# A change to a kernel

A Trainium2 kernel in Tile. Each change is traced through the code before it is run; then its result is given, and at the end why.

## The inputs

From the reference program:

~~~python
D_MODEL = 1024
BATCH = 1
SEQ = 256
DEPTH = 1
D_MIX = D_MODEL
HEAD_DIM = 64
NSA_HEADS = 8
NSA_KV_HEADS = 2
NSA_WIDTH = NSA_HEADS * HEAD_DIM
KV_W = NSA_KV_HEADS * HEAD_DIM
CONV_GROUPS = 8
CONV_WIDTH = D_MIX - NSA_WIDTH
CONV_K = 3
CMP_BLK = 32
CMP_STRIDE = 16
SEL_BLK = 64
SEL_TOPN = 8
WINDOW = 512
Q_BLK = 64
FORCE_SCORE = 1e4
REL_BUCKETS = 32
REL_MAX_DIST = 128
PEER_HEADS = 8
PEER_NKEYS = 128
PEER_EXPERTS = PEER_NKEYS * PEER_NKEYS
PEER_QDIM = 128
PEER_TOPK = 16
PEER_CHUNK = 128
EPS = 1e-6
IN_SIZES = (NSA_WIDTH, KV_W, KV_W, KV_W, KV_W, KV_W, KV_W, NSA_HEADS * 3,
            CONV_WIDTH, CONV_WIDTH, CONV_WIDTH)
IN_COLS = sum(IN_SIZES)
SPLIT_POINTS = tuple(int(v) for v in np.cumsum(IN_SIZES)[:-1])
ATT_HEADS = 8
ATT_HEAD_DIM = 128
ATT_WIDTH = ATT_HEADS * ATT_HEAD_DIM
MOBA_BLOCK = 256
MOBA_TOPK = 3
Q_CHUNK = 128
ROPE_THETA = 500000.0
ROPE_DIM = ATT_HEAD_DIM // 4
GDN_HEADS = 8
GDN_KDIM = 128
GDN_VDIM = 128
GDN_KWIDTH = GDN_HEADS * GDN_KDIM
def setup_inputs(seed=0):
    out = dict(first_inputs(seed))
    for name, value in second_inputs(seed + 1).items():
        if name != "x":
            out[name + "_2"] = value
    return out
def setup_inputs(seed=0):
    import zlib
    import numpy as np
    out = dict(_drawn_inputs(seed))
    spreads = {}
    factors = {'ln_ffn_g': 2.837, 'cmp_pe_k': 8.0, 'norm_attn_g': 3.153, 'norm_conv_g': 3.226}
    for name, (base, spread) in spreads.items():
        noise = np.random.default_rng([zlib.crc32(name.encode()), seed]).standard_normal(out[name].shape)
        drawn = base * np.exp(spread * noise) if base else spread * noise
        out[name] = __import__('jax').numpy.asarray(drawn.astype(out[name].dtype))
    for name, factor in factors.items():
        out[name] = (out[name] * factor).astype(out[name].dtype)
    return out
~~~

## The kernel

This version passes the check below. Parts that the changes do not touch are left out, as marked.

~~~python
import numpy as np
from contextlib import ExitStack
import concourse.bass as bass
import concourse.tile as tile
from concourse import mybir
from concourse._compat import with_exitstack
F32 = mybir.dt.float32
F32R = mybir.dt.float32r
F16 = mybir.dt.float16
I32 = mybir.dt.int32
U32 = mybir.dt.uint32
AF = mybir.ActivationFunctionType
ALU = mybir.AluOpType
AX = mybir.AxisListType
PSUM = bass.MemoryType.PSUM
EPS = 1e-6
NEG = -1e30
class Loads:
    def __init__(self, eng, pool, order, ahead, tag):
        self.eng, self.pool, self.order, self.n, self.tag = eng, pool, order, ahead, tag
        self.loaded = self.used = 0
        self.t = {}
    def fill(self):
        while self.loaded < min(self.used + self.n, len(self.order)):
# ... lines 25 to 28 left out
    def next(self):
        self.fill()
        t = self.t.pop(self.used)
        self.used += 1
        return t
class Splits:
    def __init__(self, nc, loads, pool, ahead):
        self.nc, self.loads, self.pool, self.n = nc, loads, pool, ahead
        self.eng = nc.vector
        self.cut = self.used = 0
        self.hl = {}
        self.part = None
    def upper(self, n=3):
        if self.part is None and self.cut < min(self.used + n, len(self.loads.order)):
            t = self.loads.next()
            h = self.pool.tile([128, 1024], F32R, tag="wh", name="wh")
            self.nc.scalar.copy(h, t)
            self.part = t, h
    def fill(self, n=None):
        n = self.n if n is None else n
        while self.cut < min(self.used + n, len(self.loads.order)):
            self.upper(n)
            t, h = self.part
            l = self.pool.tile([128, 1024], F32R, tag="wl", name="wl")
            self.eng.tensor_tensor(l, t, h.bitcast(F32), op=ALU.subtract)
# ... lines 54 to 57 left out
    def take(self, n):
        self.fill(n)
        r = [self.hl.pop(self.used + i) for i in range(n)]
        self.used += n
        return r
    def next(self):
        self.fill(1)
        r = self.hl.pop(self.used)
        self.used += 1
        self.fill()
        return r
class Robin:
    def __init__(self, width):
        self.active, self.queue, self.width = [], [], width
    def add(self, gen):
        self.queue.append(gen)
    def step(self):
        if self.queue and len(self.active) < self.width:
            self.active.append(self.queue.pop(0))
        for g in list(self.active):
            try:
                next(g)
            except StopIteration:
                self.active.remove(g)
        return bool(self.active or self.queue)
    def drain(self):
        while self.step():
            pass
# ... lines 86 to 93 stand in the diff
@with_exitstack
def tile_block(ctx, tc, a, VEC, out):
    nc = tc.nc
    V, S, P, T = nc.vector, nc.scalar, nc.gpsimd, nc.tensor
    ctx.enter_context(tc.manual_schedule())
    const = ctx.enter_context(tc.tile_pool(reuse_waits="tile", name="const", bufs=1))
    raw = ctx.enter_context(tc.tile_pool(reuse_waits="tile", name="raw", bufs=4))
    spl = ctx.enter_context(tc.tile_pool(reuse_waits="tile", name="spl", bufs=3))
    act = ctx.enter_context(tc.tile_pool(reuse_waits="tile", name="act", bufs=1))
    mmp = ctx.enter_context(tc.tile_pool(reuse_waits="tile", name="mmp", bufs=2, space=PSUM))
    xT = act.tile([128, 8, 256], F32, name="xT")
    vec = const.tile([128, a["vec"].shape[1]], F32, name="vec")
    blobs = {"vec": vec}
    def vc(name, i=0, n=None):
        b, o, w = VEC[name]
        return blobs[b][:, o + i:o + i + (w - i if n is None else n)]
    cn = vc
    ones = const.tile([128, 128], F32, name="ones")
    epst = const.tile([128, 1], F32, name="epst")
    V.memset(ones, 1.0)
    V.memset(epst, EPS)
    hH = act.tile([128, 8, 256], F32R, name="hH")
    hL = act.tile([128, 8, 256], F32R, name="hL")
    modT = const.tile([128, 48], F32, name="modT")
# ... lines 118 to 120 left out
    nsa = ph1.enter_context(tc.tile_pool(reuse_waits="tile", name="nsa", bufs=1))
    n2 = ph1.enter_context(tc.tile_pool(reuse_waits="tile", name="n2", bufs=2))
    mp = ExitStack()
    modp = mp.enter_context(tc.tile_pool(reuse_waits="tile", name="modp", bufs=1))
    modr = mp.enter_context(tc.tile_pool(reuse_waits="tile", name="modr", bufs=6))
    crow = modp.tile([1, 1024], F32, name="crow")
    nc.sync.dma_start(crow, a["c"])
    nc.sync.dma_start(xT, a["xT"])
# ... lines 129 to 132 left out
    m1 = Loads(nc.sync, modr, [a["wmod"][i] for i in ordr], 6, "mod")
    m1.fill()
    cb_ = modp.tile([128, 1024], F32, name="cb_")
    for i in range(2):
        ps = mmp.tile([128, 512], F32, tag="mm", name="cps_")
        T.matmul(ps, lhsT=ones[0:1], rhs=crow[:, 512 * i:512 * i + 512], start=True, stop=True)
        S.activation(cb_[:, 512 * i:512 * i + 512], ps, AF.Silu)
    def rstd_bc(parts, n, name, pool=n2):
        ps = mmp.tile([128, 256], F32, tag="mm", name="ss")
        for i, sq in enumerate(parts):
            T.matmul(ps, lhsT=ones, rhs=sq, start=(i == 0), stop=(i == len(parts) - 1))
        r = pool.tile([128, 256], F32, tag=name, name=name)
        S.activation(r, ps, AF.Sqrt, bias=epst, scale=1.0 / n)
# ... lines 146 to 151 stand in the diff
        m1.fill()
    A1 = const.tile([128, 8], F32, name="A1")
# ... lines 154 to 160 stand in the diff
    bias = nsa.tile([128, 8, 256], F32, name="bias")
    S.activation(sq, xT, AF.Square)
    V.tensor_scalar(b1p, vc("bmod", 8, 8), 1.0, None, op0=ALU.add)
    rs = rstd_bc([sq[:, k] for k in range(8)], 1024, "rs")
    for k in range(8):
        P.tensor_tensor(xr[:, k], xT[:, k], rs, op=ALU.mult)
    ws.eng = P
    for k in range(8):
        mod_col()
        V.tensor_scalar(A1[:, k:k + 1], modT[:, 8 + k:9 + k], b1p[:, k:k + 1], vc("lnmix", k, 1), op0=ALU.add, op1=ALU.mult)
        mod_col()
        V.tensor_tensor(modT[:, k:k + 1], modT[:, k:k + 1], vc("bmod", k, 1), op=ALU.add)
        t = n2.tile([128, 256], F32, tag="aff", name="aff")
        V.tensor_scalar(t, xr[:, k], A1[:, k:k + 1], modT[:, k:k + 1], op0=ALU.mult, op1=ALU.add)
        S.copy(hH[:, k], t)
        (V if k == 7 else P).tensor_tensor(hL[:, k], t, hH[:, k].bitcast(F32), op=ALU.subtract)
        if k in (1, 3):
            w1.n += 1
# ... lines 179 to 201 stand in the diff
    qT = nsa.tile([128, 4, 256], F32, name="qT")
    vN = nsa.tile([128, 2, 256], F32, name="vN")
    gT = nsa.tile([24, 256], F32, name="gT")
    gN = nsa.tile([128, 2, 24], F32, name="gN")
    zc = nsa.tile([128, 4, 258], F32, name="zc")
    V.memset(zc, 0.0)
    oc = nsa.tile([128, 4, 256], F32, name="oc")
    oa = nsa.tile([128, 4, 256], F32, name="oa")
# ... lines 210 to 216 stand in the diff
        yield "kc"
        S.copy(kall[:, 256:512], unit_T())
        yield
        ps = [px.tile([128, 256], F32, tag=t, name="pv", bufs=1) for t in ("s1", "s0")]
        for u in range(2):
            H, L = ws.next()
            for tt in range(2):
                s = slice(128 * tt, 128 * tt + 128)
                for kk in range(4):
                    k = 4 * u + kk
                    cs = slice(256 * kk, 256 * kk + 256)
                    T.matmul(ps[tt], lhsT=hH[:, k, s], rhs=H[:, cs], start=(k == 0), stop=False)
                    T.matmul(ps[tt], lhsT=hH[:, k, s], rhs=L[:, cs], start=False, stop=False)
                    T.matmul(ps[tt], lhsT=hL[:, k, s], rhs=H[:, cs], start=False, stop=(k == 7))
            yield
        for tt in range(2):
            S.copy(vN[:, tt], ps[tt])
        S.activation(gT, unit_T()[0:24], AF.Tanh, scale=0.5)
        yield
        for tt in range(2):
            pt = px.tile([128, 24], F32, tag="t", name="pg")
            T.transpose(pt, gT[:, 128 * tt:128 * tt + 128], cn("ident")[0:24, 0:24])
            V.tensor_scalar(gN[:, tt], pt, 0.5, 0.5, op0=ALU.mult, op1=ALU.add)
        for m in range(4):
            S.activation(qT[:, m], unit_T(), AF.Copy, scale=0.125)
            yield "q" if m == 3 else None
        for i in range(4):
            ccs = n2.tile([128, 256], F32, tag="cc", name="cc")
            S.copy(ccs, unit_T())
            yield
            V.tensor_tensor(zc[:, i, 2:258], unit_T(), ccs, op=ALU.mult)
            yield
            y = n2.tile([128, 256], F32, tag="y", name="y")
            w = lambda j: vc("convw", 3 * i + j, 1)
# ... lines 251 to 253 left out
            V.tensor_tensor(oc[:, i], unit_T(), y, op=ALU.mult)
            yield
    kcmp = kall[:, 512:528]
    PcT = nsa.tile([128, 2, 128], F32, name="PcT")
    Vbd = nsa.tile([128, 4, 128], F32, name="Vbd")
    vrep = nsa.tile([16, 128], F32, name="vrep")
    V.memset(vrep, 0.0)
    def compress():
        for i, (w2, pe) in enumerate((("wk2", "pek"), ("wv2", "pev"))):
            blk = n2.tile([128, 32, 15], F32, tag="blk", name="blk")
            src = kcT[:, i]
            win = bass.AP(tensor=src.tensor, offset=src.offset, ap=[src.ap[0], [1, 32], [16, 15]])
            V.tensor_tensor(blk, win, vc(pe).unsqueeze(2).to_broadcast([128, 32, 15]), op=ALU.add)
            yield
            ps = [px.tile([128, 16], F32, tag=t, name="cps") for t in ("t", "o")]
            for l in range(32):
                for g in range(2):
                    T.matmul(ps[g][64 * g:64 * g + 64, 0:15], lhsT=cw1[64 * g:64 * g + 64, i, l], rhs=blk[64 * g:64 * g + 64, l],
                             start=(l == 0), stop=(l == 31))
                if l % 8 == 7:
                    yield
            gl = n2.tile([128, 16], F32, tag="gl", name="gl")
            for g in range(2):
                S.activation(gl[64 * g:64 * g + 64, 0:15], ps[g][64 * g:64 * g + 64, 0:15], AF.Gelu_apprx_tanh)
            yield
            if i == 0:
                p2 = px.tile([128, 16], F32, tag="t", name="cp2")
                T.matmul(p2[:, 0:15], lhsT=vc(w2), rhs=gl[:, 0:15], start=True, stop=True)
                yield
                V.tensor_copy(kcmp[:, 0:15], p2[:, 0:15])
            else:
                p2 = px.tile([16, 128], F32, tag="t", name="cp3")
                T.matmul(p2[0:15], lhsT=gl[:, 0:15], rhs=vc(w2), start=True, stop=True)
                yield
                V.tensor_copy(vrep[0:15], p2[0:15])
                p3 = px.tile([128, 128], F32, tag="t", name="cp4")
                T.matmul(p3, lhsT=cn("rep")[0:16], rhs=vrep, start=True, stop=True)
                yield
                V.tensor_tensor(Vbd, cn("hm").rearrange("p (m c) -> p m c", m=4), p3.unsqueeze(1).to_broadcast([128, 4, 128]), op=ALU.mult)
    def cmp_attn():
        for tt in range(2):
            ps = [px.tile([128, 4, 16], F32, tag="t", name="sc") for _ in range(2)]
            for h in range(8):
                p0 = 64 * (h // 4)
                T.matmul(ps[h // 4][:, h % 4], lhsT=qT[p0:p0 + 64, h % 4, 128 * tt:128 * tt + 128], rhs=kcmp[p0:p0 + 64],
                         start=True, stop=True)
            yield
            e = n2.tile([128, 8, 16], F32, tag="ce", name="ce")
            m = n2.tile([128, 8, 1], F32, tag="cm", name="cm")
            for g in range(2):
                V.tensor_tensor(e[:, 4 * g:4 * g + 4], ps[g], vc("cbias", 128 * tt + 64 * g, 64).rearrange("p (h n) -> p h n", h=4), op=ALU.add)
            V.tensor_reduce(m, e, axis=AX.X, op=ALU.max)
            V.tensor_tensor(e, e, m.to_broadcast([128, 8, 16]), op=ALU.subtract)
            S.activation(e, e, AF.Exp)
            yield
            V.tensor_reduce(m, e, axis=AX.X, op=ALU.add)
            V.reciprocal(m, m)
            V.scalar_tensor_tensor(m, gN[:, tt].rearrange("p (h b) -> p h b", b=3)[:, :, 0:1], cn("rowm")[:, tt:tt + 1], m, ALU.mult, ALU.mult)
            V.tensor_tensor(e, e, m.to_broadcast([128, 8, 16]), op=ALU.mult)
            pt = px.tile([128, 128], F32, tag="t", name="ct")
            T.transpose(pt, e.rearrange("p h n -> p (h n)"), cn("ident"))
            yield
            S.copy(PcT[:, tt], pt)
    ops = {}
    def head(h):
        m, g = h % 4, h // 4
        p0 = 64 * g
        s1 = px.tile([128, 512], F32, tag="s1", name="s1", bufs=1)
        s0 = px.tile([128, 256], F32, tag="s0", name="s0", bufs=1)
        ks = kall[p0:p0 + 64, 0:512]
        T.matmul(s1, lhsT=qT[p0:p0 + 64, m, 128:256], rhs=ks, start=True, stop=True)
        T.matmul(s0, lhsT=qT[p0:p0 + 64, m, 0:128], rhs=ks.rearrange("p (b k) -> p b k", b=2)[:, :, 0:128], start=True, stop=True)
        yield
        e1 = n2.tile([128, 2, 256], F32, tag="e1", name="e1")
        e0 = n2.tile([128, 2, 128], F32, tag="e0", name="e0")
        mx = n2.tile([128, 4], F32, tag="mx", name="mx")
        sm = n2.tile([128, 4], F32, tag="sm", name="sm")
        for b in range(2):
            V.tensor_tensor_reduce(e0[:, b], s0[:, 128 * b:128 * b + 128], bias[:, h, 128:256], 1.0, NEG, ALU.add, ALU.max, mx[:, b:b + 1])
            V.tensor_tensor_reduce(e1[:, b], s1[:, 256 * b:256 * b + 256], bias[:, h], 1.0, NEG, ALU.add, ALU.max, mx[:, 2 + b:3 + b])
        V.tensor_scalar(mx, mx, -1.0, None, op0=ALU.mult)
        yield
        for b in range(2):
            S.activation(e0[:, b], e0[:, b], AF.Exp, bias=mx[:, b:b + 1], accum_out=sm[:, b:b + 1])
            S.activation(e1[:, b], e1[:, b], AF.Exp, bias=mx[:, 2 + b:3 + b], accum_out=sm[:, 2 + b:3 + b])
        yield
        V.reciprocal(sm, sm)
# ... lines 341 to 345 left out
        t0 = px.tile([128, 2, 256], F32, tag="t", name="t0")
        t1 = px.tile([128, 2, 128], F32, tag="t", name="t1")
# ... lines 348 to 352 left out
        p0t = n2.tile([128, 2, 256], F32, tag="p0", name="p0t")
        p1t = n2.tile([128, 2, 128], F32, tag="p1", name="p1t")
        S.copy(p0t, t0)
        V.tensor_copy(p1t, t1)
        yield
        if g == 0:
            ops[m] = px.tile([128, 256], F32, tag="o", name="ops")
            T.matmul(ops[m], lhsT=Vbd[:, m], rhs=PcT.rearrange("p t k -> p (t k)"), start=True, stop=False, skip_group_check=True)
        o = ops[m]
        for b in range(2):
            vs = lambda kt: vN[:, kt, 128 * b + 64 * g:128 * b + 64 * g + 64]
            last = (b == 1 and g == 1)
            T.matmul(o[p0:p0 + 64], lhsT=vs(0), rhs=p0t[:, b], start=False, stop=False, skip_group_check=True)
            T.matmul(o[p0:p0 + 64, 128:256], lhsT=vs(1), rhs=p1t[:, b], start=False, stop=last, skip_group_check=True)
# ... lines 367 to 372 stand in the diff
    for tag in proj():
# ... lines 374 to 422 stand in the diff
    NA = 29
    HALF = 64
    GS = 1024.0
    NA_SEG = [16 // (i + 1) for i in range(8)]
    SEG = [sum(NA_SEG[:i]) for i in range(9)]
    NC = SEG[8] + 8
    pe_ = ExitStack()
    ou = ExitStack()
    pk_p = pe_.enter_context(tc.tile_pool(reuse_waits="tile", name="pk_p", bufs=1))
    actp = pe_.enter_context(tc.tile_pool(reuse_waits="tile", name="actp", bufs=NA + 1))
# ... lines 433 to 445 left out
    pk = [actp.tile([128, 2, 128], F32, tag="act", name="pk") for _ in range(4)]
    qp = [actp.tile([128, 256], F32, tag="act", name="qp") for _ in range(8)]
# ... lines 448 to 452 left out
    for half in range(2):
        j0 = half * HALF
        ahead = NA if half else HALF
        seq += [("u", j0 + j) for j in range(ahead)]
        seq.append(("g", half))
        for j in range(HALF):
            seq.append(("v", j0 + j))
            if ahead + j < HALF:
# ... lines 461 to 467 stand in the diff
    def scores(tt):
        ts_ = slice(128 * tt, 128 * tt + 128)
        for p in range(2):
            for hh in range(2):
                ps = rps.tile([128, 4, 128], F32, tag=f"sc{p}{hh}", name="rsc")
                for h4 in range(4):
                    h = 4 * hh + h4
                    T.matmul(ps[:, h4], lhsT=qp[h][64 * p:64 * p + 64, ts_], rhs=pk[h // 2][64 * p:64 * p + 64, h % 2], start=True, stop=True)
                    scs[tt, h, p] = ps[:, h4]
    def top16(chains, n):
        wks = [rp2.tile([128, n], F32, tag="wk", name="wk") for _ in chains]
# ... lines 479 to 488 left out
    def routing(tt):
# ... lines 490 to 503 left out
        for dst, src in ((cs, v16), (ce, xf)):
            for i in range(8):
                n = NA_SEG[i]
                V.tensor_tensor(dst[:, :, SEG[i]:SEG[i] + n], src[:, :, 1, 0:n], src[:, :, 0, i:i + 1].to_broadcast([128, 8, n]), op=ALU.add)
            V.tensor_tensor(dst[:, :, SEG[8]:NC], src[:, :, 0, 8:16], src[:, :, 1, 0:1].to_broadcast([128, 8, 8]), op=ALU.add)
# ... lines 509 to 518 left out
        V.tensor_tensor(gt, tv, tv[:, :, 0:1].to_broadcast([128, 8, 16]), op=ALU.subtract)
# ... lines 520 to 522 left out
        for h in range(8):
# ... lines 524 to 526 left out
            P.tensor_tensor(eq, eq, ce[:, h].unsqueeze(1).to_broadcast([128, 16, NC]), op=ALU.mult)
            if h == 0:
                S.activation(gt, gt, AF.Exp)
            eqs.append(eq)
# ... lines 531 to 534 left out
        V.tensor_reduce(sm, gt, axis=AX.X, op=ALU.add)
        V.reciprocal(sm, sm)
        V.tensor_tensor(gt, gt, sm.to_broadcast([128, 8, 16]), op=ALU.mult)
# ... lines 538 to 553 left out
        V.tensor_scalar(r1, pg, GS, None, op0=ALU.mult)
        V.tensor_copy(gB[:, 0, ts_], r1)
        V.tensor_tensor(gB[:, 1, ts_], r1, gB[:, 0, ts_], op=ALU.subtract)
        yield 1.0, 0.0
    def gates(half, tt):
        built = made = None
        for b in range(18):
            if made is not None:
                S.activation(G[:, :, made[1]:made[1] + 8], made[0].rearrange("p t j -> p j t"), AF.Copy, scale=1.0 / GS)
                made = None
            if built is not None:
# ... lines 565 to 570 left out
            if b < 16:
# ... lines 572 to 577 left out
                V.tensor_tensor(B8, iota2[:, HALF * half:HALF * half + HALF].unsqueeze(1).to_broadcast([128, 4, HALF, 2]), bc(iT[:, 1], HALF), op=ALU.is_equal)
# ... lines 579 to 583 left out
    def aux0():
        scores(0)
        yield 0.1, 0.0
        for tt in range(2):
            yield from routing(tt)
            yield from gates(0, tt)
    def aux1():
        for tt in range(2):
            yield from gates(1, tt)
# ... lines 593 to 597 left out
    def parts(j):
        w = wgt.pop(j)
        wh = wp2.tile([128, 256], F32R, tag="whh", name="whh")
        wl = wp2.tile([128, 256], F32R, tag="wll", name="wll")
        S.copy(wh, w)
        V.tensor_tensor(wl, w, wh.bitcast(F32), op=ALU.subtract)
        wts[j] = (wh, wl)
    clk = dict(pe=0.0, dve=0.0, pool=0.0)
    state = dict(aux=aux0())
    def run_aux():
        while state["aux"] is not None and clk["dve"] < clk["pe"] + SLACK:
            c = next(state["aux"], None)
            if c is None:
                state["aux"] = None
                break
            now = clk["pe"]
# ... lines 614 to 620 stand in the diff
        now = clk["pe"]
        if state["aux"] is not None and max(clk["pool"], now) + 2.35 <= now + AHEAD:
            clk["pool"] = max(clk["pool"], now) + 2.35
            return P
        clk["dve"] = max(clk["dve"], now) + 1.14
        return V
    SLACK, AHEAD = 1.0, 4.0
    for kind, j in seq:
        if kind == "u":
# ... lines 630 to 636 stand in the diff
                nc.scalar.dma_start(dact[j - NA], t)
            else:
                t = actp.tile([128, 256], F32, tag="act", name="act")
                S.activation(t, ps, AF.Gelu_apprx_tanh)
                acts[j] = t
            clk["pe"] += 1.31
            run_aux()
        elif kind == "g":
            for _ in state["aux"] or ():
                pass
            state["aux"] = None
            if j == 0:
                ro.close()
                wp2 = pe_.enter_context(tc.tile_pool(reuse_waits="tile", name="wp2", bufs=2))
                outp = ou.enter_context(tc.tile_pool(reuse_waits="tile", name="outp", bufs=1, space=PSUM, side="right"))
                po = [outp.tile([128, 2, 256], F32, name=f"po{i}") for i in range(4)]
        else:
            us.eng = V
            if j % HALF == 0:
                gated(j)
                parts(j)
                gated(j + 1)
            if (j + 1) % HALF:
                parts(j + 1)
# ... lines 661 to 665 left out
            wh, wl = wts.pop(j)
            H, L = us.next()
            first, last = j == 0, j == NK - 1
            for k in range(8):
                o = po[k // 2][:, k % 2]
                ks = slice(128 * k, 128 * k + 128)
                T.matmul(o, lhsT=H[:, ks], rhs=wh, start=(first and k % 2 == 0), stop=False, skip_group_check=True)
                T.matmul(o, lhsT=H[:, ks], rhs=wl, start=False, stop=False, skip_group_check=True)
                T.matmul(o, lhsT=L[:, ks], rhs=wh, start=False, stop=last, skip_group_check=True)
# ... lines 675 to 677 left out
    b2 = ctx.enter_context(tc.tile_pool(reuse_waits="tile", name="b2", bufs=1))
# ... lines 679 to 684 left out
    blk2 = b2.tile([128, a["blk2"].shape[1]], F32, name="blk2")
    blobs["blk2"] = blk2
    nc.gpsimd.dma_start(blk2, a["blk2"])
    w2l = Loads(nc.sync, raw, [a["w2"][i] for i in range(a["w2"].shape[0])], 4, "raw")
    ws = Splits(nc, w2l, spl, 2)
    ws.fill()
    wpre = b2.tile([128, 8], F32, name="wpre")
    V.tensor_tensor(wpre, vc("lnfin"), vc("pre2"), op=ALU.mult)
# ... lines 693 to 699 stand in the diff
    for k in range(8):
        V.scalar_tensor_tensor(xT[:, k], po[k // 2][:, k % 2], modT[:, 40 + k:41 + k], xT[:, k], ALU.mult, ALU.add)
        q1 = nmp.tile([128, 256], F32, tag="q1", name="q1")
        q2 = nmp.tile([128, 256], F32, tag="q2", name="q2")
        S.activation(q2, xT[:, k], AF.Square, scale=vc("lnfin", k, 1))
        S.activation(q1, xT[:, k], AF.Square)
        T.matmul(sB, lhsT=ones, rhs=q2, start=(k == 0), stop=(k == 7))
        T.matmul(sA, lhsT=ones, rhs=q1, start=(k == 0), stop=(k == 7))
    ou.close()
    qs = ctx.enter_context(tc.tile_pool(reuse_waits="tile", name="qs", bufs=2, space=PSUM))
    r1 = b2.tile([128, 256], F32, name="r1")
    r12 = nmp.tile([128, 256], F32, tag="r12", name="r12", bufs=1)
    V.tensor_scalar(r12, sA, EPS, 1024.0 * EPS * EPS, op0=ALU.mult, op1=ALU.add)
    V.tensor_tensor(r12, r12, sB, op=ALU.add)
    S.activation(r12, r12, AF.Sqrt, scale=1.0 / 1024)
    S.activation(r1, sA, AF.Sqrt, bias=epst, scale=1.0 / 1024)
    S.activation(dum, epst, AF.Tanh)
    V.reciprocal(r12, r12)
    recip1 = lambda: V.reciprocal(r1, r1)
    for k in range(8):
        t = nmp.tile([128, 256], F32, tag="aff", name="aff")
        V.scalar_tensor_tensor(t, xT[:, k], wpre[:, k:k + 1], r12, ALU.mult, ALU.mult)
        S.copy(hH[:, k], t)
        (P if k % 3 == 2 else V).tensor_tensor(hL[:, k], t, hH[:, k].bitcast(F32), op=ALU.subtract)
# ... lines 724 to 731 left out
    R = b2.tile([128, 256], F32, name="R")
    RC = b2.tile([128, 2, 128], F32, name="RC")
    bC = b2.tile([128, 2, 32], F32, name="bC")
    MA = b2.tile([128, 8, 2, 384], F32, name="MA")
# ... lines 736 to 741 left out
    for i, r0 in enumerate((0, 32, 64)):
        P.tensor_copy(sel[:, 8 * i:8 * i + 8], cn("ident")[:, r0:r0 + 8].unsqueeze(2).to_broadcast([128, 8, 128]))
# ... lines 744 to 752 left out
    V.tensor_copy(bT, unit_T()[0:64])
    def decay():
        S.activation(x_, bT[0:8], AF.Identity, bias=vc("adt", 1, 1)[0:8])
        S.activation(u_, x_, AF.Abs)
        S.activation(u_, u_, AF.Exp, scale=-1.0)
        yield
        S.activation(bT[32:64], bT[32:64], AF.Tanh, scale=0.5)
        S.activation(ea, vc("adt", 0, 1)[0:8], AF.Exp)
        yield
        V.tensor_scalar(bT[32:64], bT[32:64], 0.5, 0.5, op0=ALU.mult, op1=ALU.add)
        V.tensor_scalar(z_, u_, 2.0, None, op0=ALU.add)
        yield
        V.reciprocal(z_, z_)
        yield
        V.tensor_tensor(z_, z_, u_, op=ALU.mult)
        V.tensor_tensor(z2, z_, z_, op=ALU.mult)
# ... lines 769 to 775 left out
        V.tensor_scalar(x_, x_, 0.0, None, op0=ALU.max)
# ... lines 777 to 780 left out
        for tt in range(2):
            s = slice(128 * tt, 128 * tt + 128)
            V.tensor_tensor_scan(R[0:8, s], ones[0:8], p_[:, s], 0.0, ALU.mult, ALU.add)
    ssq = qs.tile([128, 256], F32, tag="a", name="ssq")
    def conv_unit(ch):
        ps = unit_T()
        w = lambda j: vc("convw2", 4 * ch + j, 1)
        y = w3.tile([128, 256], F32, tag="y", name="y", bufs=3)
        S.activation(y, ps, AF.Copy, scale=w(3))
# ... lines 790 to 799 left out
    def sum_sq(h, i, z):
        q1 = w3.tile([128, 256], F32, tag="q1", name="q1", bufs=3)
        S.activation(q1, kq[h][:, i], AF.Square)
        late.append(lambda: T.matmul(ssq, lhsT=vc(z, 8 - h, 128), rhs=q1, start=(h == 0 and i == 0), stop=(h == 7 and i == 1)))
    rr_ = sp.tile([128, 256], F32, name="rr_")
    def key_rows():
        S.activation(rr_, ssq, AF.Sqrt, bias=epst)
        V.reciprocal(rr_, rr_)
# ... lines 808 to 810 left out
        S.copy(RH, R)
        V.tensor_tensor(RL, R, RH.bitcast(F32), op=ALU.subtract)
# ... lines 813 to 822 left out
    def gdn_head(h):
        gb = qs.tile([128, 256], F32, tag="a", name="gb")
        rb = qs.tile([128, 2, 256], F32, tag="b", name="rb")
        s1 = qs.tile([128, 2, 128], F32, tag="a", name="gs1")
        s0 = qs.tile([128, 2, 256], F32, tag="b", name="gs0")
# ... lines 828 to 830 left out
        T.matmul(s1, lhsT=kq[h][:, 0, 128:256], rhs=kq[h][:, :, 128:256], start=True, stop=True)
        T.matmul(s0, lhsT=kq[h][:, 0, 0:128], rhs=kq[h], start=True, stop=True)
# ... lines 833 to 835 left out
        V.scalar_tensor_tensor(e[:, 0], gb[:, 0:128], RC[:, 0, h:h + 1], cn("mk"), ALU.subtract, ALU.add)
        V.scalar_tensor_tensor(e[:, 1], gb[:, 128:256], RC[:, 1, h:h + 1], cn("mk"), ALU.subtract, ALU.add)
        V.tensor_tensor(dc, gb[:, 127:128], RC[:, 0, h:h + 1], op=ALU.subtract)
        S.activation(e[:, 2], gb[:, 128:256], AF.Exp, bias=dc)
# ... lines 840 to 845 left out
        for c, src, tt in ((0, s0[:, :, 0:128], 0), (1, s1, 1), (2, s0[:, :, 128:256], 0)):
            cs = slice(128 * c, 128 * c + 128)
            V.scalar_tensor_tensor(MA[:, h, :, cs], src, RC[:, tt, 96 + h:97 + h], e2[:, :, cs], ALU.mult, ALU.mult)
# ... lines 849 to 863 left out
    def invert():
# ... lines 865 to 869 left out
        for b in range(8):
            src = bass.AP(tensor=dM.tensor, offset=dM.offset + (128 + 1) * 16 * b, ap=[[16384, 16], [128, 16], [1, 16]])
# ... lines 872 to 874 left out
        for _ in range(4):
# ... lines 876 to 885 left out
        for b in range(8):
            dst = TU.rearrange("p h t u d -> p (h t u) d")[16 * b:16 * b + 16, :, 16 * b:16 * b + 16]
            src = bass.AP(tensor=dT.tensor, offset=dT.offset + 8192 * b, ap=[[16, 16], [256, 32], [1, 16]])
            nc.sync.dma_start(dst, src)
        for _ in range(4):
            yield
        def blocks(l, q):
            cl = iv["w"].tile([128, 2, 2, 128], F32, tag="cl", name="cl")
            for i in range(2):
                P.tensor_tensor(cl[:, i], MA[:, 2 * q + i, 0, 0:256].rearrange("p (t d) -> p t d", t=2),
                                vc("lv", 128 * l, 128).unsqueeze(1).to_broadcast([128, 2, 128]), op=ALU.mult)
            return cl
        nxt = blocks(0, 0)
        for l in range(3):
            for q in range(4):
# ... lines 901 to 909 left out
                S.copy(xs, px_)
# ... lines 911 to 915 left out
                if l < 2:
# ... lines 917 to 920 left out
                    V.tensor_tensor(Tm[:, hs], Tm[:, hs], pt_, op=ALU.subtract)
                V.tensor_tensor(Um[:, hs], Um[:, hs], pu_, op=ALU.subtract)
                yield
    def gdn_out(h):
        uu = iv["w"].tile([128, 2, 128], F32, tag="uu", name="uu", bufs=3)
        p1 = qs.tile([128, 128], F32, tag="a", name="p1")
        T.matmul(p1, lhsT=Um[:, h, 0], rhs=bv[:, h, 0], start=True, stop=True)
        yield
        S.copy(uu[:, 0], p1)
        yield
        p2 = qs.tile([128, 128], F32, tag="b", name="p2")
        T.matmul(p2, lhsT=MA[:, h, 0, 256:384], rhs=uu[:, 0], start=True, stop=True)
        yield
        V.tensor_tensor(bv[:, h, 1], bv[:, h, 1], p2, op=ALU.subtract)
        yield
        p3 = qs.tile([128, 128], F32, tag="a", name="p3")
        T.matmul(p3, lhsT=Um[:, h, 1], rhs=bv[:, h, 1], start=True, stop=True)
        yield
        S.copy(uu[:, 1], p3)
# ... lines 940 to 945 left out
        S.copy(bv[:, h], po_)
        for tt in range(2):
            jk = w3.tile([128, 128], F32, tag="jk", name="jk")
            S.activation(jk, bv[:, h, tt], AF.Square, accum_out=gss[:, 2 * h + tt:2 * h + tt + 1])
    gss = b2.tile([128, 16], F32, name="gss")
    def norm_b(h):
        if h == 0:
            S.activation(gss, gss, AF.Sqrt, bias=epst, scale=1.0 / 128)
            S.activation(dum, epst, AF.Tanh)
            V.reciprocal(gss, gss)
# ... lines 956 to 962 left out
        V.scalar_tensor_tensor(zb[:, h], pt, vc("gnw"), zb[:, h], ALU.mult, ALU.mult)
        yield
        yield from two_part((hH, hL), zb, [h])
    def rope():
        prev = None
        for g in range(4):
            for x in (qa, ka):
# ... lines 970 to 972 left out
                for t, o in ((xs_, 0), (sw, 256)):
                    P.tensor_tensor(t, t, vc("rope", o, 256)[0:32].unsqueeze(1).to_broadcast([32, 2, 256]), op=ALU.mult)
                if prev is not None:
                    V.tensor_tensor(prev[0], prev[0], prev[1], op=ALU.add)
                    if x is qa:
                        roped.append(g - 1)
                prev = (xs_, sw)
                yield
        V.tensor_tensor(prev[0], prev[0], prev[1], op=ALU.add)
        roped.append(3)
# ... lines 983 to 985 left out
    def att_head(h):
        while len(roped) <= h // 2:
# ... lines 988 to 1000 left out
        S.activation(e[:, 0:128], e[:, 0:128], AF.Exp, bias=mx[:, 0:1], scale=sc2, accum_out=mx[:, 2:3])
        S.activation(e[:, 128:384], e[:, 128:384], AF.Exp, bias=mx[:, 1:2], scale=sc2, accum_out=mx[:, 3:4])
        yield
        V.reciprocal(mx[:, 2:4], mx[:, 2:4])
# ... lines 1005 to 1012 left out
        S.copy(pT, pt)
        yield
        while len(gated_) <= h:
            yield
        o = qs.tile([128, 256], F32, tag="c", name="ao")
        T.matmul(o, lhsT=va[:, 0, 128 * h:128 * h + 128], rhs=pT[:, 0:256], start=True, stop=False)
# ... lines 1019 to 1021 left out
    def two_part(dst, src, hs):
        for h in hs:
            S.activation(dst[0][:, h], src[:, h], AF.Copy, scale=0.5)
            V.scalar_tensor_tensor(dst[1][:, h], src[:, h], 0.5, dst[0][:, h].bitcast(F32), ALU.mult, ALU.subtract)
            yield
    def silu_gate(z):
        ps = unit_T()
        t = w3.tile([128, 256], F32, tag="th", name="th")
        S.activation(t, ps, AF.Tanh, scale=0.5)
        V.scalar_tensor_tensor(z, t, 1.0, ps, ALU.add, ALU.mult)
        ws.upper()
    gd, at, misc = Robin(1), Robin(1), Robin(1)
    pace = [(0, 0, 0), (1, 1, 1)]
    def slot(i=1):
        for r, n in zip((gd, at, misc), pace[i]):
# ... lines 1037 to 1042 stand in the diff
    for n in range(18):
        if n < 16:
            h, i = n // 2, n % 2
            ws.eng = V if n % 3 == 2 or n < 4 else P
            y = conv_unit(8 * (1 - i) + h)
        else:
            S.copy(qa[:, n - 16], unit_T())
        if late:
            late.pop(0)()
        if last is not None:
            sum_sq(*last)
        last = None
        if prev is not None:
            h_, i_, y_ = prev
            silu(kq[h_][:, i_], y_)
            last = (h_, i_, ("zk", "zq")[i_])
        prev = (h, i, y) if n < 16 else None
        slot()
    misc.drain()
    P.memset(TU, 0.0)
    for h in range(2, 8):
        S.copy(qa[:, h], unit_T())
# ... lines 1065 to 1074 left out
    for h in range(8):
        S.copy(ka[:, h], unit_T())
# ... lines 1077 to 1084 left out
    for n in range(2):
        ps = [mmp.tile([128, 512], F32, tag="mm", name="pva") for _ in range(2)]
        for u in range(4):
            H, L = ws.next()
            for tt in range(2):
                s = slice(128 * tt, 128 * tt + 128)
                for kk in range(2):
                    k = 2 * u + kk
                    cs = slice(512 * kk, 512 * kk + 512)
                    T.matmul(ps[tt], lhsT=hH[:, k, s], rhs=H[:, cs], start=(k == 0), stop=False)
# ... lines 1095 to 1101 stand in the diff
            S.copy(va[:, tt, 512 * n:512 * n + 512], ps[tt])
    at.width = 3
    za, zb = heads(big("za", 0)), heads(big("zb", 1))
    for h in range(8):
        at.add(att_head(h))
    prev = last = None
    pace[:] = [(0, 0, 0), (1, 0, 1)]
    for h in range(9):
        y = conv_unit(16 + h) if h < 8 else None
        if prev is not None:
            vt = w3.tile([128, 256], F32, tag="vt", name="vt")
            silu(vt, prev)
            if last is not None:
                v_head(h - 2, last)
            last = vt
        prev = y
# ... lines 1118 to 1122 left out
    for h in range(8):
        silu_gate(za[:, h])
        gated_.append(h)
# ... lines 1126 to 1135 left out
    at.width = 1
    at.add(two_part((aH, aL), za, range(8)))
    gd.width = 3
    for h in range(8):
        gd.add(gdn_out(h))
    def first_out():
        for k in range(8):
            V.scalar_tensor_tensor(xT[:, k], xT[:, k], vc("lnfin", k, 1), r1, ALU.mult, ALU.mult)
# ... lines 1144 to 1146 left out
    for g in (ga_, gb_):
        for h in range(8):
            S.activation(g[:, h], unit_T(), AF.Tanh, scale=0.5)
# ... lines 1150 to 1153 left out
    def branch(xh, xl):
        H, L = ws.next()
        ps = mmp.tile([128, 256], F32, tag="mm", name="br")
        split3(nc, ps, [((H[:, 128 * k:128 * k + 128], L[:, 128 * k:128 * k + 128]), (xh[:, k], xl[:, k])) for k in range(8)], half_way)
        return ps
    gd.width = 2
# ... lines 1160 to 1170 left out
    def transposed():
        for k in range(8):
            pt = qs.tile([128, 2, 128], F32, tag="c", name="xt")
            for tt in range(2):
                T.transpose(pt[:, tt], xT[:, k, 128 * tt:128 * tt + 128], cn("ident"))
            yield
            S.copy(x3n[:, :, 128 * k:128 * k + 128], pt)
# ... lines 1178 to 1184 left out
    for k in range(8):
        t = w3.tile([128, 256], F32, tag="y", name="ob", bufs=3)
        V.scalar_tensor_tensor(t, gb_[:, k], 1.0, branch(hH, hL), ALU.add, ALU.mult)
        V.tensor_tensor(t, t, ga_[:, k], op=ALU.add)
        ws.upper()
        S.activation(mH[:, k], t, AF.Copy, scale=0.5)
        V.scalar_tensor_tensor(mL[:, k], t, 0.5, mH[:, k].bitcast(F32), ALU.mult, ALU.subtract)
# ... lines 1192 to 1196 left out
    S.activation(dum, epst, AF.Sqrt)
    for n in range(2):
        pf = [qs.tile([128, 512], F32, tag="ab"[n], name="pf") for _ in range(2)]
        ns = slice(512 * n, 512 * n + 512)
        for u in range(4):
            H, L = ws.next()
            for tt in range(2):
                s = slice(128 * tt, 128 * tt + 128)
                for kk in range(2):
                    k = 2 * u + kk
                    cs = slice(512 * kk, 512 * kk + 512)
                    T.matmul(pf[tt], lhsT=mH[:, k, s], rhs=H[:, cs], start=(k == 0), stop=False)
                    T.matmul(pf[tt], lhsT=mH[:, k, s], rhs=L[:, cs], start=False, stop=False)
                    T.matmul(pf[tt], lhsT=mL[:, k, s], rhs=H[:, cs], start=False, stop=(k == 7))
        for tt in range(2):
            jk = fin.tile([128, 512], F32, tag="jk", name="jk")
            S.activation(jk, pf[tt], AF.Square, accum_out=st[:, tt, n:n + 1])
            pw[tt, n] = fin.tile([128, 512], F32, tag=f"pw{tt}{n}", name="pw", bufs=1)
            V.tensor_tensor(pw[tt, n], pf[tt], postw[:, ns], op=ALU.mult)
    for tt in range(2):
        r = rf[:, tt:tt + 1]
        V.tensor_tensor(r, st[:, tt, 0:1], st[:, tt, 1:2], op=ALU.add)
        S.activation(r, r, AF.Sqrt, bias=epst, scale=1.0 / 1024)
        V.reciprocal(r, r)
# ... lines 1221 to 1244 left out
def _vec(blob, parts):
    off = 0
    for name, a in parts:
# ... lines 1248 to 1250 left out
def layout(inp):
    g = {k: np.asarray(v) for k, v in inp.items()}
    f32 = np.float32
    L = {}
# ... lines 1255 to 1302 left out
    def cw1(a):
# ... lines 1304 to 1324 left out
    parts = [
# ... lines 1326 to 1345 left out
    for mm in range(4):
# ... lines 1347 to 1361 left out
    half = 16
# ... lines 1363 to 1381 left out
~~~

## The check

Each version is built for the chip and then run in the instruction-level simulator with its race detector on. The run must end, and the outputs must be finite and agree with the reference within bounds. A version can fail by a data race, a semaphore race, a deadlock, NaN or inf, wrong values, a read of memory that it has not written, or a refusal by the build. The simulator fills memory that was never written with NaN and refuses most reads of bytes that still belong to an earlier tile. Tile gives a tile its slot at its first write; tiles of one tag take their slots in the order in which the code first writes them, while other ready work may be reordered; a deadlock over slots is found when the kernel is built.

## Change 1, to the kernel above

~~~diff
--- before.py
+++ after.py
@@ -86,8 +86,8 @@
 def split3(nc, out, pairs, mid=None):
     n = len(pairs)
     for i, ((wh, wl), (xh, xl)) in enumerate(pairs):
-        if mid is not None and i == n // 2:
-            mid()
+        if mid is not None:
+            mid(i)
         nc.tensor.matmul(out, lhsT=wh, rhs=xh, start=(i == 0), stop=False)
         nc.tensor.matmul(out, lhsT=wh, rhs=xl, start=False, stop=False)
         nc.tensor.matmul(out, lhsT=wl, rhs=xh, start=False, stop=(i == n - 1))
@@ -146,6 +146,8 @@
         V.reciprocal(r, r)
         return r
     def mod_col():
+        if m1.used == 48:
+            return
         u = ordr[m1.used]
         t = m1.next()
         V.tensor_tensor_reduce(t, t, cb_, 1.0, 0.0, ALU.mult, ALU.add, modT[:, u:u + 1])
@@ -154,7 +156,7 @@
     A2 = const.tile([128, 8], F32, name="A2")
     b1p = const.tile([128, 8], F32, name="b1p")
     sq = nsa.tile([128, 8, 256], F32, tag="sq", name="sq")
-    xr = nsa.tile([128, 8, 256], F32, name="xr")
+    xr = nsa.tile([128, 8, 256], F32, tag="xr", name="xr")
     nsav = nsa.tile([128, a["nsav"].shape[1]], F32, name="nsav")
     blobs["nsav"] = nsav
     cw1 = nsa.tile([128, 2, 32, 64], F32, name="cw1")
@@ -179,23 +181,25 @@
             ws.fill(w1.n)
     w1.n = 4
     ws.eng = P
-    hooks = []
-    def half_way():
-        for f in hooks:
-            f()
-    def unit_T():
+    hooks, marks = [], {2, 4, 6}
+    def half_way(i):
+        if i in marks:
+            for f in hooks:
+                f()
+    def unit_T(parts=None):
         H, L = ws.next()
         ps = mmp.tile([128, 256], F32, tag="mm", name="pj")
-        split3(nc, ps, [((H[:, 128 * k:128 * k + 128], L[:, 128 * k:128 * k + 128]), (hH[:, k], hL[:, k])) for k in range(8)], half_way)
+        split3(nc, ps, [((H[:, 128 * k:128 * k + 128], L[:, 128 * k:128 * k + 128]), x) for k, x in enumerate(parts or h_parts)], half_way)
         return ps
-    def units_T(outs, ks=range(8)):
+    def units_T(outs, parts):
         hl = ws.take(len(outs))
-        for k in ks:
+        for k, (xh, xl) in enumerate(parts):
             for ps, (H, L) in zip(outs, hl):
                 wh, wl = H[:, 128 * k:128 * k + 128], L[:, 128 * k:128 * k + 128]
-                T.matmul(ps, lhsT=wh, rhs=hH[:, k], start=(k == ks[0]), stop=False)
-                T.matmul(ps, lhsT=wh, rhs=hL[:, k], start=False, stop=False)
-                T.matmul(ps, lhsT=wl, rhs=hH[:, k], start=False, stop=(k == ks[-1]))
+                T.matmul(ps, lhsT=wh, rhs=xh, start=(k == 0), stop=False)
+                T.matmul(ps, lhsT=wh, rhs=xl, start=False, stop=False)
+                T.matmul(ps, lhsT=wl, rhs=xh, start=False, stop=(k == 7))
+    h_parts = [(hH[:, k], hL[:, k]) for k in range(8)]
     kcT = nsa.tile([128, 2, 256], F32, name="kcT")
     kall = nsa.tile([128, 528], F32, name="kall")
     V.memset(kall, 0.0)
@@ -210,7 +214,7 @@
     px = ph1.enter_context(tc.tile_pool(reuse_waits="tile", name="px", bufs=2, space=PSUM))
     def proj():
         o3 = [mmp.tile([128, 256], F32, tag="mm", name="pj") for _ in range(2)] + [px.tile([128, 256], F32, tag="o", name="pj")]
-        units_T(o3)
+        units_T(o3, h_parts)
         for i in range(2):
             S.copy(kcT[:, i], o3[i])
         S.copy(kall[:, 0:256], o3[2])
@@ -367,6 +371,35 @@
         yield
         if g == 1:
             S.copy(oa[:, m], ops.pop(m))
+    mix = {}
+    heads_done = []
+    def counted(g):
+        yield from g
+        heads_done.append(1)
+    def norm_attn():
+        while len(heads_done) < 8:
+            yield
+        S.activation(dum, epst, AF.Sqrt)
+        sqm = n2.tile([128, 4, 256], F32, tag="sqm", name="sqm", bufs=1)
+        S.activation(sqm, oa, AF.Square)
+        yield
+        ps = px.tile([128, 256], F32, tag="t", name="ss")
+        for k in range(4):
+            T.matmul(ps, lhsT=ones, rhs=sqm[:, k], start=(k == 0), stop=(k == 3))
+        yield
+        r = n2.tile([128, 256], F32, tag="rs", name="rs")
+        S.activation(r, ps, AF.Sqrt, bias=epst, scale=1.0 / 512)
+        yield
+        V.reciprocal(r, r)
+        ahl = nsa.tile([128, 2, 4, 256], F32R, tag="xr", name="ahl")
+        for k in range(4):
+            t = n2.tile([128, 256], F32, tag="aff", name="aff")
+            V.scalar_tensor_tensor(t, oa[:, k], vc("nmix", k, 1), r, ALU.mult, ALU.mult)
+            S.copy(ahl[:, 0, k], t)
+            P.tensor_tensor(ahl[:, 1, k], t, ahl[:, 0, k].bitcast(F32), op=ALU.subtract)
+            mix[k] = ahl[:, 0, k], ahl[:, 1, k]
+            yield
+    dum = const.tile([128, 1], F32, name="dum")
     rr = Robin(1)
     hooks.append(rr.step)
     n = 0
@@ -374,49 +407,72 @@
         n += 1
         if n == 1:
             nc.sync.dma_start(nsav, a["nsav"])
-            for i in range(2):
-                nc.sync.dma_start(cw1[:, i], a["cw1"][i])
+        if n in (2, 4):
+            nc.sync.dma_start(cw1[:, n // 2 - 1], a["cw1"][n // 2 - 1])
+        if n == 3:
+            rr.add(compress())
+        if n == 6:
             nc.sync.dma_start(bias, a["rbias"])
-            rr.add(compress())
         if tag == "q" and rr.width == 1:
-            n_q = n
             rr.add(cmp_attn())
             rr.width = 3
             for m in range(4):
-                rr.add(head(m))
-                rr.add(head(m + 4))
-        rr.step()
-        mod_col()
+                rr.add(counted(head(m)))
+                rr.add(counted(head(m + 4)))
+            rr.add(norm_attn())
+        if n > 7:
+            mod_col()
+            mod_col()
     rr.drain()
     hooks.clear()
     while m1.used < 40:
         mod_col()
+    sqc = n2.tile([128, 4, 256], F32, tag="sqm", name="sqc", bufs=1)
+    for i in range(4):
+        S.activation(sqc[:, i], oc[:, i], AF.Square)
     V.tensor_tensor(modT[:, 16:40], modT[:, 16:40], vc("bmod", 16, 24), op=ALU.add)
     V.scalar_tensor_tensor(A2, modT[:, 32:40], 1.0, vc("lnffn"), ALU.add, ALU.mult)
-    for half, src in ((1, oc), (0, oa)):
-        sqm = n2.tile([128, 4, 256], F32, tag="sqm", name="sqm")
-        S.activation(sqm, src, AF.Square)
-        r = rstd_bc([sqm[:, k] for k in range(4)], 512, "rs")
-        for k in range(4):
-            t = n2.tile([128, 256], F32, tag="aff", name="aff")
-            kk = 4 * half + k
-            V.scalar_tensor_tensor(t, src[:, k], vc("nmix", kk, 1), r, ALU.mult, ALU.mult)
-            S.copy(hH[:, kk], t)
-            V.tensor_tensor(hL[:, kk], t, hH[:, kk].bitcast(F32), op=ALU.subtract)
+    ps = px.tile([128, 256], F32, tag="s1", name="ss", bufs=1)
+    for i in range(4):
+        T.matmul(ps, lhsT=ones, rhs=sqc[:, i], start=(i == 0), stop=(i == 3))
+    r = n2.tile([128, 256], F32, tag="rs", name="rs")
+    S.activation(r, ps, AF.Sqrt, bias=epst, scale=1.0 / 512)
+    V.reciprocal(r, r)
+    for k in range(4, 8):
+        t = n2.tile([128, 256], F32, tag="aff", name="aff")
+        V.scalar_tensor_tensor(t, oc[:, k - 4], vc("nmix", k, 1), r, ALU.mult, ALU.mult)
+        S.copy(hH[:, k], t)
+        P.tensor_tensor(hL[:, k], t, hH[:, k].bitcast(F32), op=ALU.subtract)
+        mix[k] = hH[:, k], hL[:, k]
     sq2 = nsa.tile([128, 8, 256], F32, tag="sq", name="sq2")
+    ss2 = px.tile([128, 256], F32, tag="s0", name="ss2", bufs=1)
+    mixed = [mix[k] for k in range(8)]
+    o3 = [mmp.tile([128, 256], F32, tag="mm", name="pj") for _ in range(2)] + [px.tile([128, 256], F32, tag="o", name="pj")]
+    units_T(o3, mixed)
     for k in range(8):
-        V.scalar_tensor_tensor(xT[:, k], unit_T(), modT[:, 16 + k:17 + k], xT[:, k], ALU.mult, ALU.add)
+        ps = o3[k] if k < 3 else unit_T(mixed)
+        V.scalar_tensor_tensor(xT[:, k], ps, modT[:, 16 + k:17 + k], xT[:, k], ALU.mult, ALU.add)
         S.activation(sq2[:, k], xT[:, k], AF.Square)
+        if k > 2:
+            for i in {3: range(3)}.get(k, [k - 1]):
+                T.matmul(ss2, lhsT=ones, rhs=sq2[:, i], start=(i == 0), stop=False)
         mod_col()
     V.tensor_tensor(modT[:, 40:48], modT[:, 40:48], vc("bmod", 40, 8), op=ALU.add)
-    rs2 = rstd_bc([sq2[:, k] for k in range(8)], 1024, "rs")
-    for k in range(8):
-        t = n2.tile([128, 256], F32, tag="aff", name="aff")
-        t2 = n2.tile([128, 256], F32, tag="aff2", name="aff2")
-        V.scalar_tensor_tensor(t, xT[:, k], A2[:, k:k + 1], rs2, ALU.mult, ALU.mult)
-        V.tensor_scalar(t2, t, modT[:, 24 + k:25 + k], None, op0=ALU.add)
-        S.copy(hH[:, k], t2)
-        V.tensor_tensor(hL[:, k], t2, hH[:, k].bitcast(F32), op=ALU.subtract)
+    T.matmul(ss2, lhsT=ones, rhs=sq2[:, 7], start=False, stop=True)
+    rs2 = n2.tile([128, 256], F32, tag="rs", name="rs2")
+    S.activation(rs2, ss2, AF.Sqrt, bias=epst, scale=1.0 / 1024)
+    V.reciprocal(rs2, rs2)
+    prev = None
+    for k in range(9):
+        if k < 8:
+            t = n2.tile([128, 256], F32, tag="aff", name="aff")
+            V.scalar_tensor_tensor(t, xT[:, k], A2[:, k:k + 1], rs2, ALU.mult, ALU.mult)
+            S.activation(hH[:, k], t, AF.Identity, bias=modT[:, 24 + k:25 + k])
+        if prev is not None:
+            V.scalar_tensor_tensor(hL[:, k - 1], prev, modT[:, 23 + k:24 + k], hH[:, k - 1].bitcast(F32), ALU.add, ALU.subtract)
+        prev = t
+    q2 = [mmp.tile([128, 256], F32, tag="mm", name="pj") for _ in range(2)]
+    units_T(q2, h_parts)
     mp.close()
     ph1.close()
     NK = 128
@@ -461,7 +517,9 @@
                 seq.append(("u", j0 + ahead + j))
     ul = Loads(nc.sync, raw, [pu[j] if k == "u" else pv[j] for k, j in seq if k != "g"], 4, "raw")
     us = Splits(nc, ul, spl, 2)
-    for h in range(8):
+    for h in range(2):
+        S.copy(qp[h], q2[h])
+    for h in range(2, 8):
         S.copy(qp[h], unit_T())
     ul.fill()
     scs = {}
@@ -614,7 +672,9 @@
             clk["dve"] = max(clk["dve"], now) + c[0]
             if c[1]:
                 clk["pool"] = max(clk["pool"], now, clk["dve"]) + c[1]
-    def mid_aux():
+    def mid_aux(i):
+        if i != 4:
+            return
         clk["pe"] += 1.31
         run_aux()
     def pick():
@@ -630,7 +690,7 @@
             us.eng = pick()
             H, L = us.next()
             ps = mmp.tile([128, 256], F32, tag="mm", name="au")
-            split3(nc, ps, [((H[:, 128 * k:128 * k + 128], L[:, 128 * k:128 * k + 128]), (hH[:, k], hL[:, k])) for k in range(8)], mid_aux)
+            split3(nc, ps, [((H[:, 128 * k:128 * k + 128], L[:, 128 * k:128 * k + 128]), x) for k, x in enumerate(h_parts)], mid_aux)
             if NA <= j < HALF:
                 t = wp.tile([128, 256], F32, tag="out", name="aout", bufs=3)
                 S.activation(t, ps, AF.Gelu_apprx_tanh)
@@ -693,7 +753,6 @@
     V.tensor_scalar(vc("convw2"), vc("convw2"), 0.5, None, op0=ALU.mult)
     nm = ExitStack()
     nmp = nm.enter_context(tc.tile_pool(reuse_waits="tile", name="nmp", bufs=3))
-    dum = b2.tile([128, 1], F32, name="dum")
     S.activation(dum, epst, AF.Sqrt)
     sA = mmp.tile([128, 256], F32, tag="mm", name="sA")
     sB = mmp.tile([128, 256], F32, tag="mm", name="sB")
@@ -1037,6 +1096,8 @@
             for _ in range(n):
                 r.step()
     hooks.append(lambda: slot(0))
+    marks.clear()
+    marks.add(4)
     recip1()
     misc.add(decay())
     prev = last = None
@@ -1095,7 +1156,7 @@
                     T.matmul(ps[tt], lhsT=hH[:, k, s], rhs=L[:, cs], start=False, stop=False)
                     T.matmul(ps[tt], lhsT=hL[:, k, s], rhs=H[:, cs], start=False, stop=(k == 7))
                 if tt == 0:
-                    half_way()
+                    half_way(4)
             ws.upper()
             slot()
         for tt in range(2):
~~~

### Trace

1. Hunks in order.
- `split3`: `mid` is called with `i` for each of the 8 pairs.
- `mod_col`: returns at 48.
- `xr` gets tag "xr" in `nsa`.
- `half_way(i)`: fires at 2, 4, 6. `unit_T` and `units_T` take parts; `h_parts` is new.
- `norm_attn`, `counted`, `mix`, and `dum` in `const` are new. `ahl` is in tag "xr", `sqm` has bufs=1, and `ss` is in px "t".
- proj loop: the DMAs move, `compress` is added at n=3, `rr.step()` is gone, and `mod_col` runs twice after n=7.
- Tail: `sqc`, px "s1", `ss2` in px "s0", `o3`, `units_T(o3, mixed)`, a skewed hH/hL loop, and `q2` in both mm slots.
- `mid_aux(i)`, `marks.clear(); marks.add(4)`, `half_way(4)`.

2. `mid_aux` returns unless `i != 4` is false. With n=8 the old test was `i == n // 2` = 4, so it is the same place. Phase 3 sets marks to {4}, and the direct caller passes 4. Whether left-out lines call `split3` or `half_way` otherwise is not visible.

3. Are the moved loads written before they are read? Yields of `proj`: n=1 "kc", 2 after kall, 3 and 4 for u=0,1, 5 after gT, 6 to 9 for q (9 is "q"). Only `unit_T` steps the Robin now. `compress` enters at n=3, but u=1 has no hook, so its first step is in the gT unit, after n=4. `cw1[:, 0]` (n=2) and `cw1[:, 1]` (n=4) are both issued earlier. `bias` at n=6 precedes the heads at n=9, and `nsav` is at n=1.

4. Compress steps: 1 blk; 2-5 matmuls; 6 gl; 7 cp2; 8 kcmp copy and blk; 9-12; 13 gl; 14 cp3; 15 cp4; 16 Vbd. gT gives sweeps 1-3, q units give 4-15. At n=5 the "t" cps tile is live while two `pg` tiles pass. The first pg's reader is already issued, so the other slot can serve both. The earlier version held cp2 live at the same point (7 steps by n=5), so a free slot rather than strict rotation is what it needed too.

5. After "q", where do the sweeps fall? The first conv group has units A (`ccs`), B (`zc`), C (`oc`). A contains sweeps 16, 17, 18, B contains 19, 20, 21, and C starts with 22. Sweep 16 finishes compress (Vbd) and does cmp_attn step 1; sweep 17 does cmp 2 and head(0) 1; sweep 21 does cmp 6 and head(0) 5; sweep 22 does cmp 7. Cmp 6 writes `ct` for tt=1, and cmp 7 holds `S.copy(PcT[:, tt], pt)`. PcT is complete before head(0)'s ops matmul, since cmp is first in the active list, if head(0) reaches it at step 6 or later.

6. Is tag "t" (2 slots) enough at sweep 21? Head yields printed: after s0, after mx, after exp, after the p0t/p1t copies, and after the ops matmuls. Lines 341-345, between `V.reciprocal(sm, sm)` and `t0`, are left out, as are 348-352. If 341-345 end in a yield, as each other stage does, then t0 and t1 are first written in head step 5, sweep 21, right after `ct`. That makes three tiles: ct, t0, t1. The last waits for the `S.copy` of ct, issued only in sweep 22.

7. What lies between on the queues? `tc.manual_schedule()` makes TensorE issue in the order written, so unit B's pairs 6 and 7 stand behind the blocked transpose. Then unit C begins with `ws.next()`, which cuts ahead through `self.nc.scalar.copy(h, t)`. "wh" has 3 slots. With C current and two ahead (D, E), E takes B's slot, free only after B's last matmul. `tc.manual_schedule()` makes ScalarE issue in the order written, so that copy stands ahead of `S.copy(PcT...)`. Cycle: transpose t1 -> S.copy(PcT) -> S.copy(wh of E) -> B's matmuls -> transpose t1. The look-ahead of this first `ws` is left out; the two printed later ones are 2.

8. Did the old schedule have the same cycle? Old compress took its step 15 at the n=9 `rr.step()`, together with cmp 1. Cmp 2 was in A's middle, cmp 3 at n=10, cmp 4 in B, cmp 5 at n=11, cmp 6 in C's middle, and cmp 7 in the loop step right after C (if 251-253 hold no yield). Between cmp 6 and cmp 7 only the rest of C's matmuls and a VectorE `oc` product were issued, with no ScalarE weight copy. So ct could drain there. Removing `rr.step()` from the loop body puts a `ws.next()` between the two sweeps. The exposure is new.

9. If 341-345 hold no yield, t0/t1 are written in sweep 20 and ct in sweep 21 waits for head step 5 in that same sweep. No main instruction is between them, so that variant closes.

10. Heads against heads: each starts one sweep after the last, and older ones come first in `active`, so a head copies t0/t1 before the next writes its own. norm_attn waits on `len(heads_done) < 8` and is last in the queue; the drain ends it.

11. `mod_col`: at least 16 + 2*(N-7) calls, then `while m1.used < 40`, then 8 more with the guard at 48. Columns 40-47 can be made early, but their bmod add comes after the k loop, where used is 48. `modT[:, 16:40]` is complete before its add, provided `ordr` (left out) ends with 40..47, as the old code also needed.

12. `ahl` is 2*4*256 words, equal to xr's 8*256, whose last read precedes. mix indices: oa with nmix 0-3, oc with 4-7, as before. Pool ops have SBUF operands only. `ss2`: i=0,1,2 at k=3, then 3..6, then 7 with stop; start only at i=0, alone in its bank.

13. Skewed loop: hL[k-1] uses `modT[:, 23 + k]`, which is column 24+(k-1). "aff" holds t_k and prev, two slots. At k=8 prev is t_7. The arithmetic closes.

14. `take(3)` holds three wh tiles of three. `o3` uses both mm slots plus "o"; k=3's unit comes after `o3[0]` is read. `q2` holds both mm slots until the qp copies; lines 433-445 and 448-452 between are left out, and an mm tile there would block too. SBUF does not grow noticeably: sqm loses one buffer and aff2 is gone.

15. Weighing: values, indices, first writes and space come out right. The one serious place is tag "t" at sweep 21, where ct, t0 and t1 need three of two slots and the releasing copy sits behind a weight copy that needs unit B. It rests on a yield in left-out lines and a look-ahead of 2, both likely but unseen. The forecast is a deadlock found at build, held with moderate confidence.

Verdict before the run: it deadlocks (chance of passing: 46 in 100).

### Result

The version deadlocked.

~~~text
DeadlockException: Deadlock detected!
Tile mod_979 (needed by I-980, InstDMACopy from kernel.py::26) is waiting for a slot of tag 'mod' (without tag= or offset=, a tile's tag is its name) of pool 'modr' (bufs=6); all of that tag's slots are held by mod_754, mod_757, mod_800, mod_803, mod_880, mod_883.
Tile wh_988 (needed by I-989, InstTensorCopy from kernel.py::45) is waiting for a slot of tag 'wh' (without tag= or offset=, a tile's tag is its name) of pool 'spl' (bufs=3); all of that tag's slots are held by wh_759, wh_806, wh_885.
Tile t1_958 (needed by I-961, InstMatmult from kernel.py::355) is waiting for a slot of tag 't' of pool 'px' (bufs=2); all of that tag's slots are held by ct_955, t0_957.
If the tiles on a line above must be live at the same time, raise bufs= for their tag or give some of them another tag.
  line 1439, in kernel: with tile.TileContext(nc) as tc:
~~~

## Trying a fix

Steps 6 and 7 found it: `ct_955` and `t0_957` hold both slots of tag 't', `t1_958` waits, and `wh_988` finds `wh_759`, `wh_806` and `wh_885` held. The repair must issue ct's releasing copy within ct's own sweep, ahead of the heads; a third PSUM slot is unnecessary.

~~~diff
--- before.py
+++ after.py
@@ -317,6 +317,6 @@
             pt = px.tile([128, 128], F32, tag="t", name="ct")
             T.transpose(pt, e.rearrange("p h n -> p (h n)"), cn("ident"))
-            yield
             S.copy(PcT[:, tt], pt)
+            yield
     ops = {}
     def head(h):
~~~

The copy out of ct now follows its transpose directly, and `cmp_attn` precedes every head in `active`, so ct's slot frees before t1 asks. No weight copy comes between. The number of sweeps stays seven, so later scores and heads keep their places, and memory totals do not change. The remaining risk is a fault hidden behind this one, in the tail or in left-out lines; the printed slot counts there close, so a pass is likelier than not. Chance of passing: 77 in 100.

The patched version passed the check.

The run confirms that the deadlock is gone and no second fault shows under the check, though the patched version was not run on a chip. It cures the fault: `ct` is released in the sweep that writes it, with no added slot or narrowed `rr.width`. Given up is the gap between transpose and copy: ScalarE now has that wait queued one sweep sooner. No single hunk of the change was tested alone. The "must" in the try claims too much: the run shows that this place for the copy works, not that no other place would.

## Why change 1 failed

A slot of a tag comes free only after its tile's last use, and on ScalarE, which under `tc.manual_schedule()` issues in the order written, that use cannot pass an earlier copy that is waiting. So a release issued behind work that needs the blocked unit never runs. Before the change, the `rr.step()` in the loop body likely kept the release ahead of the next unit's `ws.next()`; left-out lines of the conv group bear on that.

On a chip. The build stops while the instructions are being ordered, so no program exists and nothing reaches a chip.

The trace in hindsight. The forecast was right. Steps 6 and 7 decided it, and the pass of the patched version, which moves only the releasing copy, bears them out.

Step 10 is false: "each starts one sweep after the last". `head(0)` starts in sweep 17 and `head(4)` in 18, but `rr.width` is then full. `head(1)` would start in 23, after `cmp_attn` leaves in 22.

Step 9 is false too. In its variant `head(4)`, started in sweep 18, would write its own `t0` and `t1` in sweep 21 after `ct`, so three tiles would again need two slots and that variant would not close. The ids `ct_955`, `t0_957`, `t1_958` speak against that variant: one id lies between `ct` and `t0`, with no room for the `p0t` and `p1t` tiles and copies that `head(0)` would put there.

Step 6 rested on an unseen yield, step 7 on an unseen look-ahead, and step 8 on left-out lines of the conv group. The three holders of "wh" fit a look-ahead of 2. Step 8's account of the earlier schedule is not tested by these runs, and its "only" leaves out the steps of `head(0)` and `head(4)` that follow cmp 6 in the same sweep.

To carry over. When a change moves the points where interleaved generators step, recount which tiles of a shared tag are live in each sweep. Then check whether the instruction that frees one is issued, on its engine's in-order queue, behind an instruction that itself waits, directly or through others, for the write blocked on that slot.
